# A change to a kernel

A Trainium2 kernel in raw Bass. Each change is traced through the code before it is run; then its result is given, and at the end why.

## The inputs

From the reference program:

~~~python
D_MODEL = 2048
BATCH = 1
SEQ = 256
DEPTH = 1
CHUNK = 64
Q_BLOCK = 128
MLA_HEADS = 8
MLA_Q_LORA = 512
MLA_KV_LORA = 256
MLA_NOPE = 128
MLA_ROPE = 64
MLA_V = 128
ROPE_THETA = 10000.0
FOX_HEADS = 8
FOX_HEAD_DIM = 128
D_FF = 4 * D_MODEL
EPS = 1e-6
OFF_CQ = 0
OFF_CKV = OFF_CQ + MLA_Q_LORA
OFF_KR = OFF_CKV + MLA_KV_LORA
OFF_FQ = OFF_KR + MLA_ROPE
OFF_FK = OFF_FQ + FOX_HEADS * FOX_HEAD_DIM
OFF_FV = OFF_FK + FOX_HEADS * FOX_HEAD_DIM
OFF_FF = OFF_FV + FOX_HEADS * FOX_HEAD_DIM
OFF_G = OFF_FF + FOX_HEADS
D_IN = OFF_G + 2 * D_MODEL
kernel_name = "hybrid_mla_fox_gated_block"
_drawn_inputs = setup_inputs
def setup_inputs(seed: int = 0) -> dict:
    key = jax.random.key(seed)
    ks = jax.random.split(key, 20)
    f32 = jnp.float32
    def w(k, shape, fan_in):
        return jax.random.normal(k, shape, f32) * (fan_in ** -0.5)
    def gain(k, shape):
        return 1.0 + 0.02 * jax.random.normal(k, shape, f32)
    return {
        "x": jax.random.normal(ks[0], (BATCH, SEQ, D_MODEL), f32),
        "attn_norm": gain(ks[1], (DEPTH, D_MODEL)),
        "w_in": w(ks[2], (DEPTH, D_MODEL, D_IN), D_MODEL),
        "fox_f_bias": jax.random.uniform(ks[3], (DEPTH, FOX_HEADS), f32, 1.0, 6.0),
        "q_norm": gain(ks[4], (DEPTH, MLA_Q_LORA)),
        "w_uq": w(ks[5], (DEPTH, MLA_Q_LORA, MLA_HEADS * (MLA_NOPE + MLA_ROPE)), MLA_Q_LORA),
        "kv_norm": gain(ks[6], (DEPTH, MLA_KV_LORA)),
        "w_ukv": w(ks[7], (DEPTH, MLA_KV_LORA, MLA_HEADS * (MLA_NOPE + MLA_V)), MLA_KV_LORA),
        "w_mla_branch": w(ks[8], (DEPTH, MLA_HEADS * MLA_V, D_MODEL), MLA_HEADS * MLA_V),
        "w_fox_branch": w(ks[9], (DEPTH, FOX_HEADS * FOX_HEAD_DIM, D_MODEL), FOX_HEADS * FOX_HEAD_DIM),
        "w_out": w(ks[10], (DEPTH, D_MODEL, D_MODEL), D_MODEL),
        "mlp_norm": gain(ks[11], (DEPTH, D_MODEL)),
        "w_up": w(ks[12], (DEPTH, D_MODEL, D_FF), D_MODEL),
        "w_down": w(ks[13], (DEPTH, D_FF, D_MODEL), D_FF),
        "final_norm": gain(ks[14], (D_MODEL,)),
    }
def setup_inputs(seed=0):
    import zlib
    import numpy as np
    out = dict(_drawn_inputs(seed))
    spreads = {}
    factors = {'attn_norm': 8.0, 'q_norm': 8.0, 'kv_norm': 8.0, 'mlp_norm': 9.471, 'final_norm': 7.739}
    for name, (base, spread) in spreads.items():
        noise = np.random.default_rng([zlib.crc32(name.encode()), seed]).standard_normal(out[name].shape)
        drawn = base * np.exp(spread * noise) if base else spread * noise
        out[name] = __import__('jax').numpy.asarray(drawn.astype(out[name].dtype))
    for name, factor in factors.items():
        out[name] = (out[name] * factor).astype(out[name].dtype)
    return out
~~~

## The kernel

This version passes the check below. Parts that the changes do not touch are left out, as marked.

~~~python
import math
from contextlib import ExitStack
import numpy as np
import concourse.bass as bass
from concourse import mybir
F32 = mybir.dt.float32
F32R = mybir.dt.float32r
ALU = mybir.AluOpType
ACT = mybir.ActivationFunctionType
AX = mybir.AxisListType
P = 128
D = 2048
T = 256
TB = T // P
CHUNK = 64
HEADS = 8
DH = 128
ROPE = 64
Q_LORA, KV_LORA = 512, 256
D_FF = 4 * D
ROPE_THETA = 10000.0
EPS = 1e-6
KT = D // P
KQ, KKV = Q_LORA // P, KV_LORA // P
OFF_CKV = Q_LORA
OFF_KR = OFF_CKV + KV_LORA
OFF_FQ = OFF_KR + ROPE
OFF_FK = OFF_FQ + HEADS * DH
OFF_FV = OFF_FK + HEADS * DH
OFF_FF = OFF_FV + HEADS * DH
OFF_G = OFF_FF + HEADS
SLABS, COLS = 4, 256
UNIT = SLABS * COLS
RING = 4
WARM_UPS = 7
MLP_PARTS = 2
# ... lines 37 to 40 left out
FF = ROPE
class Stage:
    def __init__(self, name, groups, units):
        self.name, self.groups, self.units = name, groups, units
        self.g0 = self.u0 = 0
# ... lines 46 to 67 left out
        s.g0, s.u0 = g, u
# ... lines 69 to 71 left out
STAGES, N_GROUPS, N_UNITS = make_stages()
S = {s.name: s for s in STAGES}
assert N_UNITS % RING == 0
def make_due():
    due = [[] for _ in range(N_UNITS)]
    for s in STAGES:
        lead = RING if s.units > 1 else RING - 1
        for g in range(s.groups):
            last = s.u0 + (g // 2 if s.units == 0.5 else (g + 1) * s.units - 1)
# ... lines 81 to 87 left out
C_SIN = C_COS + T
C_ONE = C_SIN + T
# ... lines 90 to 94 left out
C_COUNT = C_EPS + 1
# ... lines 96 to 106 left out
    for col, keep in ((C_MASK_FOX, p[None, :] <= p[:, None]),
                      (C_MASK_MLA, p[None, :] // CHUNK <= p[:, None] // CHUNK)):
# ... lines 109 to 128 left out
def program(nc, stream, x_t, consts, gains, out_t):
# ... lines 130 to 133 left out
    raw = at("raw", 0, RING, SLABS, COLS)
    hl = at("hl", 16 * kib, RING, SLABS, 2, COLS, dt=F32R)
    H = 48 * kib
    o_fox = at("o_fox", H, HEADS, 2, T, dt=F32R)
    resid = at("resid", H, KT, T)
    o = H + 16 * kib
    cst = at("cst", o, C_COUNT)
# ... lines 141 to 143 left out
    zsum = at("zsum", o + 13 * kib, 2, T)
# ... lines 145 to 149 left out
    assert C_COUNT * 4 <= 8 * kib and G_COUNT * 4 <= 512
    A = o + 25 * kib
# ... lines 152 to 154 left out
    v_mla = at("v_mla", A + 16 * kib, TB, HEADS * DH)
# ... lines 156 to 160 left out
    v_fox = at("v_fox", B + 16 * kib, TB, HEADS * DH)
    cq_hl = at("cq_hl", B + 24 * kib, KQ, 2, T, dt=F32R)
# ... lines 163 to 166 left out
    u_hl = at("u_hl", A, D_FF // P // MLP_PARTS, 2, T, dt=F32R)
    C = B + 32 * kib
    x_in = at("x_in", C, KT, T)
    gate = at("gate", C, 2 * KT, T)
    cq_z = at("cq_z", C, KQ, T)
    ckv_z = at("ckv_z", C + 4 * kib, KKV, T)
    cq_sq = at("cq_sq", C + 6 * kib, KQ, T)
    ckv_sq = at("ckv_sq", C + 10 * kib, KKV, T)
    cq_n = at("cq_n", C + 12 * kib, KQ, T)
    ckv_n = at("ckv_n", C + 16 * kib, KKV, T)
# ... lines 177 to 185 left out
    E = C + 32 * kib
    ckv_hl = at("ckv_hl", E, KKV, 2, T, dt=F32R)
# ... lines 188 to 191 left out
    std_col = at("std_col", E + 14 * kib, 5, TB)
    rstd_col = at("rstd_col", E + 14 * kib + 64, 5, TB)
    sq = at("sq", E + 15 * kib, 2, T)
    sq_sum = at("sq_sum", E + 17 * kib, 2, 2, T)
    assert sbuf0 + E + 21 * kib <= nc.sbuf_usable_end, (sbuf0 + E + 21 * kib, nc.sbuf_usable_end)
    ctx = ExitStack()
    with ctx:
        sem = lambda name: ctx.enter_context(nc.semaphore(name))
        bank = ctx.enter_context(nc.psum_tensor("bank", [P, 8, 512], F32))
        unit_loaded = [sem(f"unit_loaded{i}") for i in range(RING)]
        unit_hi = sem("unit_hi")
        unit_split = sem("unit_split")
        halves_used = sem("halves_used")
        group_low = sem("group_low")
        group_out = sem("group_out")
        consts_in = sem("consts_in")
        x_loaded = [sem(f"x_loaded{i}") for i in range(4)]
        X_LOADED = (32, 16, 16, 16)
        resid_in = sem("resid_in")
        zeroed = sem("zeroed")
# ... lines 212 to 217 stand in the diff
        rstd_col_done = sem("rstd_col_done")
        rstd_spread = sem("rstd_spread")
        rstd_ready = sem("rstd_ready")
        scaled = sem("scaled")
        normed = sem("normed")
        norm_hi = sem("norm_hi")
        norm_split = sem("norm_split")
        rope_ready = sem("rope_ready")
        pair_used = sem("pair_used")
# ... lines 227 to 233 left out
        prob_ready = sem("prob_ready")
        transposed = sem("transposed")
        prob_t_ready = sem("prob_t_ready")
        mixed = sem("mixed")
        o_hi = sem("o_hi")
        o_split = sem("o_split")
        gate_done = sem("gate_done")
        full_ready = sem("full_ready")
        full_hi = sem("full_hi")
# ... lines 243 to 248 stand in the diff
        resid_split = sem("resid_split")
        gain_done = sem("gain_done")
        final_done = sem("final_done")
        stored = sem("stored")
        vec_step = sem("vec_step")
        pool_step = sem("pool_step")
        qr_swapped = sem("qr_swapped")
        block = ctx.enter_context(nc.Block())
        FULL0 = {"y_mla": 0}
        for i in range(MLP_PARTS):
            FULL0[f"up{i}"] = S["y_mla"].groups + i * FF_GROUPS
        X_NORM, Q_NORM, KV_NORM, MLP_NORM, LAST_NORM = range(5)
        NORMED0 = {Q_NORM: 0, KV_NORM: KQ // 2}
        SPLIT0 = {Q_NORM: 0, KV_NORM: KQ}
        RESID0 = {"w_out": 0, "down0": S["w_out"].groups, "down1": 2 * S["w_out"].groups}
        OUT_PIECES = [slice(0, 1), *(slice(k, k + 2) for k in range(1, KT - 1, 2)), slice(KT - 1, KT)]
        FROM_X = ("cq", "ckv", "krff", "fq", "fk", "fv", "gates")
        SHORT0, SHORT_GROUPS = S["uq_nope"].g0, S["y_fox"].g0 - S["uq_nope"].g0
        def run(eng, stage, first, last, body):
            if 2 * stage.units % RING:
                for g in range(first, last):
                    body(g, g)
                return
            if (last - first) % 2:
                body(first, first)
                first += 1
            if last - first == 2:
                body(first, first)
                body(first + 1, first + 1)
            elif last > first:
                with eng.Fori(0, (last - first) // 2) as i:
                    body(i * 2 + first, first)
                    body(i * 2 + (first + 1), first + 1)
        def slots_of(stage, g, j):
            if stage.units == 0.5:
                return [(stage.u0 + g // 2, (stage.u0 + j // 2) % RING)]
            n = stage.units
            return [(g * n + (stage.u0 + k), (stage.u0 + j * n + k) % RING) for k in range(n)]
        def unit_index(stage, g, k):
            return stage.u0 + g // 2 if stage.units == 0.5 else stage.u0 + g * stage.units + k
        LOOP_FROM = {"fk": 2, "gates": 10, "y_mla": 3, "up0": 2}
        def walk(eng, split, take):
            for stage in STAGES:
                def turn(g, j, stage=stage):
                    if stage.units == 0.5 and j % 2:
                        return
                    for k in range(max(1, int(stage.units))):
# ... lines 296 to 298 left out
                first = LOOP_FROM.get(stage.name, 0)
                while first < stage.groups and any(
                        s is not stage for k in range(max(1, int(stage.units)))
                        for s, _ in DUE[unit_index(stage, first, k)]):
                    first += 1
                if stage.name in ("cq", "fq", "y_fox"):
                    first = stage.groups
                last = stage.groups - (2 if stage is STAGES[-1] else 0)
                for g in range(min(first, stage.groups)):
                    turn(g, g)
                if first < last:
                    run(eng, stage, first, last, turn)
                    first = last
                for g in range(first, stage.groups):
# ... lines 313 to 330 stand in the diff
        @block.sync
        def _(sp):
# ... lines 333 to 339 stand in the diff
                    sp.dma_start(raw[:, k], stream[bass.ds(turn * RING + k, 1)].rearrange("a p s c -> p (a s) c"))\
                      .then_inc(unit_loaded[k], 16)
            for i, tiles in enumerate(OUT_PIECES):
                sp.wait_ge(final_done, i + 1)
                sp.dma_start(out_t[:, tiles], final[:, tiles]).then_inc(stored, 16)
            sp.wait_ge(stored, 16 * len(OUT_PIECES))
        @block.gpsimd
        def _(pool):
            nc.gpsimd.memset(k_rope[:], 0.0).then_inc(zeroed, 1)
            for i in range(4):
                x4 = x_in[:, 4 * i:4 * i + 4]
                pool.wait_ge(x_loaded[i], X_LOADED[i])
                nc.gpsimd.tensor_tensor(x_sq[:, i], x4, x4, ALU.mult).then_inc(x_squared, 1)
                if i:
                    pool.wait_ge(x_squared, 2 * i)
                    nc.gpsimd.tensor_tensor(x_sq[:, 0], x_sq[:, 0], x_sq[:, i], ALU.add).then_inc(x_squared, 1)
            pool.wait_ge(x_squared, 7)
            nc.gpsimd.tensor_tensor(x_sq[:, 0, 0:2], x_sq[:, 0, 0:2], x_sq[:, 0, 2:4],
                                    ALU.add).then_inc(squares_ready, 1)
# ... lines 359 to 370 stand in the diff
            for g in range(S["y_fox"].groups):
                gs = slice(KT + 2 * g, KT + 2 * g + 2)
                pool.wait_ge(group_out, S["y_fox"].g0 + g + 1)
                nc.gpsimd.tensor_tensor(gate[:, gs], gate[:, gs], pair_sum[:, g % 2], ALU.mult).then_inc(pair_used, 1)
            pool.wait_ge(halves_used, halves_until(S["y_fox"], S["y_fox"].groups - 1))
            pool.dma_start(resid[:], x_t).then_inc(resid_in, 16)
            done = S["y_fox"].groups
            pool.wait_ge(pair_used, done)
            for g in range(S["y_mla"].groups):
                pool.wait_ge(group_out, S["y_mla"].g0 + g + 1)
                gs = slice(2 * g, 2 * g + 2)
                nc.gpsimd.tensor_tensor(gate[:, gs], gate[:, gs], pair_sum[:, g % 2], ALU.mult).then_inc(pair_used, 1)
# ... lines 383 to 385 left out
                nc.gpsimd.tensor_tensor(full[:, g % 2], gate[:, gs], gate[:, KT + 2 * g:KT + 2 * g + 2],
                                        ALU.add).then_inc(full_ready, 1)
        @block.tensor
        def _(pe):
            def norm_sum(norm, b, tiles):
                if norm == MLP_NORM:
                    pe.wait_ge(resid_summed, S["w_out"].groups)
                else:
                    pe.wait_ge(squares_ready, norm + 1)
                for tb in range(TB):
                    for i, tile in enumerate(tiles):
                        last = nc.tensor.matmul(bank[:, b, T + tb:T + tb + 1], tile[:, tb * P:tb * P + P],
# ... lines 398 to 410 stand in the diff
                for tb in range(TB):
                    last = nc.tensor.transpose(bank[:, b, tb * P:tb * P + P],
# ... lines 413 to 418 stand in the diff
                k = 0
                units = slots_of(stage, g, j)
                for ui, (n, slot) in enumerate(units):
                    pe.wait_ge(unit_split, n + 1)
                    slabs = range(SLABS)
                    if stage.units == 0.5:
# ... lines 425 to 437 stand in the diff
                                                     start=first, stop=False)
# ... lines 439 to 448 stand in the diff
                assert k == k_tiles
            def x_ready(ui):
                pe.wait_ge(x_split, ui + 1)
            def x_ready_then_sum(ui):
# ... lines 453 to 459 stand in the diff
                    spread(Q_NORM, 4)
                    spread(KV_NORM, 5)
            def resid_ready(ui):
                pe.wait_ge(resid_split, 2 * (ui + 1))
                if ui == 3:
                    norm_sum(MLP_NORM, 4, [sq_sum[:, 0, k] for k in range(2)])
            def spread_mlp(ui):
                if ui == 0:
                    spread(MLP_NORM, 4)
            def plain(stage, tile, k_tiles, first=0, last=None, **kw):
                last = stage.groups if last is None else last
                def body(g, j):
                    group(stage, g, j, lambda k: tile[:, k], k_tiles, **kw)
                run(pe, stage, first, last, body)
            def scores(i, branch):
# ... lines 475 to 481 left out
                for hh in range(2):
                    h = 2 * i + hh
                    for qs, ks, c0 in ((slice(0, P), slice(0, P), 0), (slice(P, T), slice(0, T), P)):
                        dst = bank[:, 4 + hh, c0:c0 + ks.stop]
                        if branch == "fox":
                            nc.tensor.matmul(dst, fq[:, h, qs], fk[:, h, ks], start=True, stop=False)
                            last = nc.tensor.matmul(dst, left[:, qs], right[:, hh, ks], start=False, stop=True)
                        else:
                            nc.tensor.matmul(dst, qn[:, h, qs], kn[:, h, ks], start=True, stop=False)
                            last = nc.tensor.matmul(dst, qr[:, i, qs], k_rope[:, hh, ks], start=False, stop=True)
                last.then_inc(scored, 1)
            def transposes(i, branch):
                done = i + 4 * (branch == "mla")
                pe.wait_ge(prob_ready, done + 1)
                if done:
                    pe.wait_ge(o_split, done)
                for hh in range(2):
                    for piece in range(3):
                        last = nc.tensor.transpose(bank[:, 6 + hh, piece * P:piece * P + P],
                                                   prob[:, hh, piece], cst[:, C_IDENT:C_IDENT + P])
                last.then_inc(transposed, 1)
            def mix(i, branch):
                v = v_fox if branch == "fox" else v_mla
                if i == 0 and branch == "fox":
                    pe.wait_ge(scaled, S["fv"].g0 + S["fv"].groups)
                elif i == 0:
                    pe.wait_ge(group_out, S["ukv_v"].g0 + S["ukv_v"].groups)
                pe.wait_ge(prob_t_ready, i + 4 * (branch == "mla") + 1)
                for hh in range(2):
                    cs = slice((2 * i + hh) * DH, (2 * i + hh + 1) * DH)
                    nc.tensor.matmul(bank[:, 6, hh * T:hh * T + T], v[:, 0, cs],
                                     prob_t[:, hh, 0:2].rearrange("p b q -> p (b q)"), start=True, stop=False)
                    last = nc.tensor.matmul(bank[:, 6, hh * T + P:hh * T + T], v[:, 1, cs],
                                            prob_t[:, hh, 2], start=False, stop=True)
                last.then_inc(mixed, 1)
# ... lines 517 to 523 left out
                            scores(g // 2 + 1, branch)
                    else:
                        mix(g // 2, branch)
            pe.wait_ge(zeroed, 1)
            for _ in range(WARM_UPS):
                nc.tensor.matmul(bank[:, 7, 0:T], k_rope[:, 0, 0:P], k_rope[:, 1], start=True, stop=True)
            plain(S["cq"], x_hl, KT, last=1, ready=x_ready)
            plain(S["cq"], x_hl, KT, first=1, ready=x_ready_then_sum)
            plain(S["ckv"], x_hl, KT)
# ... lines 533 to 540 stand in the diff
            plain(S["fv"], x_hl, KT, values=True)
            pe.wait_ge(scaled, S["fk"].g0 + S["fk"].groups)
            attend(S["gates"], x_hl, KT, "fox")
            plain(S["gates"], x_hl, KT, first=8)
            pe.wait_ge(norm_split, KQ + KKV)
            plain(S["uq_nope"], cq_hl, KQ)
            plain(S["uq_rope"], cq_hl, KQ)
            plain(S["ukv_k"], ckv_hl, KKV)
            plain(S["ukv_v"], ckv_hl, KKV, values=True)
            pe.wait_ge(group_out, S["ukv_v"].g0 + 1)
            pe.wait_ge(o_split, HEADS // 2)
            attend(S["y_fox"], o_fox, HEADS, "mla")
            def mla_ready(ui):
                pe.wait_ge(o_split, HEADS // 2 + 2 * (ui + 1))
            plain(S["y_mla"], o_mla, HEADS, ready=mla_ready)
            def merged_ready(ui):
                pe.wait_ge(full_split, 2 * (ui + 1))
            plain(S["w_out"], m_hl, KT, ready=merged_ready)
            for i in range(MLP_PARTS):
                up = S[f"up{i}"]
                if i == 0:
                    plain(up, hn_hl, KT, last=1, ready=resid_ready)
                    plain(up, hn_hl, KT, first=1, last=2, ready=spread_mlp)
                    plain(up, hn_hl, KT, first=2)
                else:
# ... lines 566 to 572 stand in the diff
        def _(act):
            def unit_to_hi(n, slot):
                act.wait_ge(unit_loaded[slot], (n - slot) * (16 // RING) + 16)
                if not isinstance(n, int) or n >= RING:
                    units_free(n)
                nc.scalar.activation(hl[:, slot, :, 0], raw[:, slot], ACT.Copy).then_inc(unit_hi, 1)
            def units_free(n):
                act.wait_ge(halves_used, n * 2 - 2 * (RING - 1))
            def low_half(stage, g, j):
                b0 = pair_of(stage, j)
                act.wait_ge(halves_used, halves_until(stage, g))
                if stage.g0 + j >= 2:
                    act.wait_ge(group_out, g + (stage.g0 - 1))
                scale = {"fq": FOX_SCALE, "uq_nope": MLA_SCALE, "uq_rope": MLA_SCALE}.get(stage.name, 1.0)
                n = 1 if stage.name == "krff" else 2
                nc.scalar.activation(part[:, (stage.g0 + j) % 2, 0:n], bank[:, b0:b0 + n, T:], ACT.Copy,
                                     scale=scale).then_inc(group_low, 1)
            def root(norm, b, d):
                act.wait_ge(squares_summed, norm + 1)
                sums = bank[:, 6:8, 0] if norm == LAST_NORM else bank[:, b, T:T + TB]
                nc.scalar.activation(std_col[:, norm], sums, ACT.Sqrt, scale=1.0 / d,
                                     bias=cst[:, C_EPS:C_EPS + 1]).then_inc(std_done, 1)
            def square_resid(stage, g):
                act.wait_ge(resid_done, g + (RESID0[stage.name] + 1))
                nc.scalar.activation(sq[:], resid[:, bass.ds(2 * g, 2)], ACT.Square).then_inc(resid_squared, 1)
            def resid_gain(g, dst, gcol, done):
                for b in range(2):
                    nc.scalar.activation(dst(bass.ds(2 * g + b, 1)), resid[:, bass.ds(2 * g + b, 1)], ACT.Copy,
                                         scale=gain[:, bass.ds(2 * g + (gcol + b), 1)]).then_inc(done, 1)
            def norm_his(norm, kt, src, dst, gcol):
                for k in range(kt):
                    if k % 2 == 0:
                        act.wait_ge(normed, NORMED0[norm] + k // 2 + 1)
                    nc.scalar.activation(dst[:, k, 0], src[:, k], ACT.Copy,
# ... lines 607 to 610 left out
            def exps(i):
                act.wait_ge(max_ready, i + 1)
                for hh in range(2):
                    for q, piece in ((0, slice(0, 1)), (1, slice(1, 3))):
# ... lines 615 to 618 left out
            def prob_t_copy(i):
                act.wait_ge(transposed, i + 1)
                nc.scalar.activation(prob_t[:], bank[:, 6:8, 0:3 * P].rearrange("p b (k q) -> p b k q", k=3),
                                     ACT.Copy).then_inc(prob_t_ready, 1)
            def out_hi(i):
# ... lines 624 to 626 left out
                nc.scalar.activation(dst[:, h:h + 2, 0], bank[:, 6].rearrange("p (h t) -> p h t", h=2),
# ... lines 628 to 637 left out
            def value_hi(stage, g, j, dst):
                f = g + FULL0[stage.name]
                if stage.name != "y_mla":
                    act.wait_ge(relu_ready, f + (1 - FULL0["up0"]))
                    nc.scalar.activation(full[:, j % 2], relu[:], ACT.Square).then_inc(full_ready, 1)
# ... lines 643 to 645 left out
            def split(stage, g, j, k):
                if stage.name == "cq" and g == 0:
                    act.wait_ge(x_loaded[k], X_LOADED[k])
                    for i in range(4 * k, 4 * k + 4):
                        nc.scalar.activation(x_hl[:, i, 0], x_in[:, i], ACT.Copy,
                                             scale=gain[:, G_ATTN + i:G_ATTN + i + 1]).then_inc(x_hi, 1)
                elif stage.name == "cq" and k == 3:
                    act.wait_ge(consts_in, 16)
                    root(X_NORM, 4, D)
# ... lines 655 to 668 stand in the diff
                elif name == "fq" and g == 1:
                    norm_his(Q_NORM, KQ, cq_n, cq_hl, G_Q)
                elif name == "fq" and g == 2:
                    norm_his(KV_NORM, KKV, ckv_n, ckv_hl, G_KV)
                elif name == "fk" and g == 0:
                    act.wait_ge(ff_abs, 1)
                    nc.scalar.activation(ff_c[FF:], ff_b[FF:], ACT.Exp, scale=-1.0).then_inc(ff_exp, 1)
                    act.wait_ge(ff_exp, 1)
                    nc.scalar.activation(ff_b[FF:], ff_c[FF:], ACT.Ln,
                                         bias=cst[FF:, C_ONE:C_ONE + 1]).then_inc(ff_ln, 1)
                elif name == "fv" and j == stage.groups - 1:
# ... lines 680 to 682 left out
                elif name == "gates":
                    act.wait_ge(scaled, g + stage.g0)
# ... lines 685 to 687 left out
                elif name == "uq_nope" and g == 0:
                    act.wait_ge(scaled, S["gates"].g0 + S["gates"].groups)
                    sigmoids(S["gates"].groups - 1)
                elif name == "ukv_v" and g == stage.groups - 1:
# ... lines 692 to 694 left out
                elif name == "y_mla":
                    if j:
                        value_hi(stage, g - 1, j - 1, m_hl)
                    if j == stage.groups - 1:
                        value_hi(stage, g, j, m_hl)
                elif name == "w_out":
                    square_resid(stage, g)
                    resid_gain(g, lambda k: hn_hl[:, k, 0], G_MLP, resid_hi)
                elif name.startswith("up"):
                    value_hi(stage, g, j, u_hl)
                elif name == "down1":
# ... lines 706 to 712 stand in the diff
        @block.vector
        def _(dve):
            steps = [0]
            def then_wait(ins):
                steps[0] += 1
                ins.then_inc(vec_step, 1)
                dve.wait_ge(vec_step, steps[0])
            def unit_to_lo(n, slot):
                dve.wait_ge(unit_hi, n + 1)
                nc.vector.tensor_tensor(hl[:, slot, :, 1], raw[:, slot], hl[:, slot, :, 0].bitcast(F32),
                                        ALU.subtract).then_inc(unit_split, 1)
            def high_half(stage, g, j):
                b0 = pair_of(stage, j)
                dve.wait_ge(group_low, g + (stage.g0 + 1))
                low, name = part[:, (stage.g0 + j) % 2], stage.name
                merging = {"y_fox": 0, "y_mla": S["y_fox"].groups}.get(name)
                if merging is not None and merging + j >= 2:
                    dve.wait_ge(pair_used, g + (merging - 1))
                two = bass.ds(2 * g, 2)
                dst = {"cq": lambda: cq_z[:, two], "ckv": lambda: ckv_z[:, two],
                       "krff": lambda: kr_z[:], "fq": lambda: fq[:, two], "fk": lambda: fk[:, two],
                       "fv": lambda: v_fox[:, :, bass.ds(COLS * g, COLS)], "gates": lambda: gate[:, two],
                       "uq_nope": lambda: qn[:, two], "uq_rope": lambda: qr_z[:, g],
                       "ukv_k": lambda: kn[:, two],
                       "ukv_v": lambda: v_mla[:, :, bass.ds(COLS * g, COLS)]}.get(name, lambda: zsum[:] if merging is None else pair_sum[:, j % 2])()
                high, total = bank[:, b0:b0 + 2, 0:T], zsum[:]
                if name == "krff":
                    high, low, total = bank[:, b0, 0:T], low[:, 0], zsum[:, 0]
# ... lines 741 to 743 left out
                if name in ("fq", "uq_nope", "uq_rope"):
                    scale = FOX_SCALE if name == "fq" else MLA_SCALE
                    ins = nc.vector.scalar_tensor_tensor(dst, high, scale, low, ALU.mult, ALU.add)
                else:
                    ins = nc.vector.tensor_tensor(dst, high, low, ALU.add)
                ins.then_inc(group_out, 1)
# ... lines 750 to 752 left out
                if name == "fv":
                    for tb in range(TB):
                        ins = nc.vector.tensor_scalar(v_fox[:, tb, bass.ds(COLS * g, COLS)], zsum[:, tb],
                                                      rstd_col[:, X_NORM, tb:tb + 1], None, ALU.mult)
                elif name == "krff":
                    ins = nc.vector.tensor_tensor(final_dst, total, rstd[:, X_NORM], ALU.mult)
                else:
                    ins = nc.vector.tensor_tensor(final_dst, total, rstd_both(X_NORM), ALU.mult)
                ins.then_inc(scaled, 1)
                dve.wait_ge(scaled, g + (stage.g0 + 1))
# ... lines 763 to 767 left out
            def take_rstd(norm):
                dve.wait_ge(rstd_spread, norm + 1)
                nc.vector.tensor_copy(rstd[:, norm], bank[:, 5 if norm == KV_NORM else 4, 0:T])\
                  .then_inc(rstd_ready, 1)
                dve.wait_ge(rstd_ready, norm + 1)
            def summed(stage, g):
                dve.wait_ge(group_out, g + (stage.g0 + 1))
            def norm(norm, kt, src, tmp, dst, gcol):
                take_rstd(norm)
                for j in range(kt // 2):
                    nc.vector.tensor_tensor(tmp[:, 2 * j:2 * j + 2], src[:, 2 * j:2 * j + 2], rstd_both(norm),
                                            ALU.mult).then_inc(normed, 1)
                dve.wait_ge(normed, NORMED0[norm] + kt // 2)
                for k in range(kt):
                    dve.wait_ge(norm_hi, SPLIT0[norm] + k + 1)
                    nc.vector.scalar_tensor_tensor(dst[:, k, 1], tmp[:, k], gain[:, gcol + k:gcol + k + 1],
                                                   dst[:, k, 0].bitcast(F32), ALU.mult,
                                                   ALU.subtract).then_inc(norm_split, 1)
            def sum_resid_squares(stage, g, i):
                n = g + (RESID0[stage.name] - (i * S["down0"].groups) + 1)
                dve.wait_ge(resid_squared, n)
                nc.vector.tensor_tensor(sq_sum[:, i], sq_sum[:, i], sq[:], ALU.add).then_inc(resid_summed, 1)
                dve.wait_ge(resid_summed, n)
# ... lines 791 to 794 left out
            def rotate_keys():
                r = slice(0, ROPE)
                then_wait(swap_halves(kr_swap, kr_z, ROPE))
                then_wait(nc.vector.tensor_tensor(kr_swap[r], kr_swap[r], cst[r, C_SIN:C_SIN + T], ALU.mult))
                then_wait(nc.vector.tensor_tensor(kr_z[r], kr_z[r], cst[r, C_COS:C_COS + T], ALU.mult))
                then_wait(nc.vector.tensor_tensor(k_rope[r, 0], kr_z[r], kr_swap[r], ALU.add))
                nc.vector.tensor_copy(k_rope[ROPE:, 1], k_rope[r, 0]).then_inc(rope_ready, 1)
            def forget_logits():
                f = slice(FF, P)
                then_wait(nc.vector.tensor_scalar(ff_a[f], kr_z[f], gain[f, G_FBIAS:G_FBIAS + 1], None, ALU.add))
                then_wait(nc.vector.scalar_tensor_tensor(ff_b[f], ff_a[f], -1.0, ff_a[f], ALU.mult, ALU.max))
                nc.vector.tensor_scalar(ff_a[f], ff_a[f], 0.0, None, ALU.min).then_inc(ff_abs, 1)
                dve.wait_ge(ff_abs, 1)
            def forget_sums():
                f = slice(FF, P)
                dve.wait_ge(ff_ln, 1)
                then_wait(nc.vector.tensor_tensor(ff_a[f], ff_a[f], ff_b[f], ALU.subtract))
                then_wait(nc.vector.tensor_tensor_scan(ff_c[f], cst[f, C_ONE:C_ONE + 1].broadcast_to([P - FF, T]), ff_a[f], 0.0,
                                                       ALU.mult, ALU.add))
                then_wait(nc.vector.tensor_copy(ff_hi[f], ff_c[f]))
                hi = ff_hi[f].bitcast(F32)
                nc.vector.tensor_tensor(ff_b[f], ff_c[f], hi, ALU.subtract)
                then_wait(nc.vector.tensor_scalar(ff_a[f], hi, cst[f, C_PART:C_PART + 1], None, ALU.mult))
                then_wait(nc.vector.scalar_tensor_tensor(ff_c[f], ff_b[f], cst[f, C_PART + 1:C_PART + 2], ff_a[f],
                                                         ALU.mult, ALU.add))
                then_wait(nc.vector.tensor_scalar(left[f], ff_c[f], cst[f, C_LEFT:C_LEFT + 1],
                                                  cst[f, C_LEFT + 1:C_LEFT + 2], ALU.mult, ALU.add))
            def bias_factor(i):
                f = slice(FF, P)
                if i:
                    dve.wait_ge(scored, i)
                for hh in range(2):
                    h = 2 * i + hh
                    ins = nc.vector.tensor_scalar(right[f, hh], ff_c[f], cst[f, C_RIGHT_M + h:C_RIGHT_M + h + 1],
                                                  cst[f, C_RIGHT_N + h:C_RIGHT_N + h + 1], ALU.mult, ALU.add)
                ins.then_inc(bias_ready, 1)
            def maxima(i):
                dve.wait_ge(scored, i + 1)
                c = C_MASK_FOX if i < 4 else C_MASK_MLA
                mask = cst[:, c:c + 3 * P].unsqueeze(1).broadcast_to([P, 2, 3 * P])
                then_wait(nc.vector.tensor_tensor(prob[:].rearrange("p h k q -> p h (k q)"), bank[:, 4:6, 0:3 * P],
                                                  mask, ALU.add))
                nc.vector.tensor_reduce(cols[:, 0, 0:2], prob[:, :, 0], AX.X, ALU.max)
                then_wait(nc.vector.tensor_reduce(cols[:, 0, 2:4], prob[:, :, 1:3].rearrange("p h k q -> p h (k q)"),
                                                  AX.X, ALU.max))
                nc.vector.tensor_scalar(cols[:, 1], cols[:, 0], -1.0, None, ALU.mult).then_inc(max_ready, 1)
                if i < 3:
                    bias_factor(i + 1)
            def normalize(i):
                dve.wait_ge(exp_done, 4 * (i + 1))
                then_wait(nc.vector.reciprocal(cols[:, 3], cols[:, 2]))
                for hh in range(2):
                    for q, piece in ((0, slice(0, 1)), (1, slice(1, 3))):
                        c = 2 * q + hh
                        ins = nc.vector.tensor_scalar(prob[:, hh, piece], prob[:, hh, piece],
                                                      cols[:, 3, c:c + 1], None, ALU.mult)
                ins.then_inc(prob_ready, 1)
            def out_lo(i):
# ... lines 853 to 855 left out
                nc.vector.tensor_tensor(dst[:, h:h + 2, 1], bank[:, 6].rearrange("p (h t) -> p h t", h=2),
                                        dst[:, h:h + 2, 0].bitcast(F32), ALU.subtract).then_inc(o_split, 1)
# ... lines 858 to 876 left out
            def add_resid(stage, g):
                summed(stage, g)
                two = bass.ds(2 * g, 2)
                nc.vector.tensor_tensor(resid[:, two], resid[:, two], zsum[:], ALU.add).then_inc(resid_done, 1)
                dve.wait_ge(resid_done, g + (RESID0[stage.name] + 1))
                if stage.name == "w_out":
                    for b in range(2):
                        one = bass.ds(2 * g + b, 1)
                        dve.wait_ge(resid_hi, g * 2 + (b + 1))
                        ins = nc.vector.scalar_tensor_tensor(
                            hn_hl[:, one, 1], resid[:, one], gain[:, bass.ds(2 * g + (G_MLP + b), 1)],
                            hn_hl[:, one, 0].bitcast(F32), ALU.mult, ALU.subtract)
                    ins.then_inc(resid_split, 1)
                    sum_resid_squares(stage, g, 0)
                elif stage.name == "down1":
# ... lines 892 to 903 stand in the diff
                nc.vector.scalar_tensor_tensor(relu[:], zsum[:], 0.0, rstd_both(MLP_NORM), ALU.max,
                                               ALU.mult).then_inc(relu_ready, 1)
                dve.wait_ge(relu_ready, f + (1 - FULL0["up0"]))
                value_lo(stage, g, j, u_hl)
            def split(stage, g, j, k):
                if stage.name == "cq" and g == 0:
                    for i in range(4 * k, 4 * k + 4):
                        dve.wait_ge(x_hi, i + 1)
                        ins = nc.vector.scalar_tensor_tensor(
                            x_hl[:, i, 1], x_in[:, i], gain[:, G_ATTN + i:G_ATTN + i + 1],
                            x_hl[:, i, 0].bitcast(F32), ALU.mult, ALU.subtract)
                    ins.then_inc(x_split, 1)
                elif stage.name == "cq" and k == 3:
# ... lines 917 to 920 left out
            def take(stage, g, j):
                name = stage.name
                if name == "cq" and g == 0:
                    take_rstd(X_NORM)
                elif name == "w_out" and j == 0:
                    dve.wait_ge(resid_in, 16)
                if stage is STAGES[-1] and j == stage.groups - 1:
# ... lines 928 to 930 left out
                if name == "krff":
                    dve.wait_ge(consts_in, 16)
                    dve.wait_ge(zeroed, 4)
                    rotate_keys()
                elif name == "fq" and g == 0:
                    reciprocal_rms(Q_NORM)
                    reciprocal_rms(KV_NORM)
                elif name == "fq" and g == 1:
                    norm(Q_NORM, KQ, cq_z, cq_n, cq_hl, G_Q)
                elif name == "fq" and g == 2:
                    norm(KV_NORM, KKV, ckv_z, ckv_n, ckv_hl, G_KV)
# ... lines 942 to 946 left out
                elif name == "fv" and j == stage.groups - 1:
# ... lines 948 to 952 left out
                elif name == "ukv_v" and g == stage.groups - 1:
# ... lines 954 to 956 left out
                elif name == "y_mla":
                    if j:
                        value_lo(stage, g - 1, j - 1, m_hl)
                    if j == stage.groups - 1:
                        value_lo(stage, g, j, m_hl)
                elif name in RESID0:
# ... lines 963 to 970 left out
            for tiles in OUT_PIECES:
                dve.wait_ge(gain_done, tiles.stop)
                n = tiles.stop - tiles.start
                nc.vector.tensor_tensor(final[:, tiles], final_gain[:, tiles],
                                        bank[:, 5, 0:T].unsqueeze(1).broadcast_to([P, n, T]),
                                        ALU.mult).then_inc(final_done, 1)
def pack_stream(w_in, w_uq, w_ukv, w_mla_branch, w_fox_branch, w_out, w_up, w_down):
    stream = np.empty((N_UNITS, P, SLABS, COLS), w_in.dtype)
    at = [0]
    def columns(w, k_first=0, k_count=None):
        k_count = w.shape[0] // P if k_count is None else k_count
        w = w[k_first * P:(k_first + k_count) * P]
        groups = w.shape[1] // COLS
        units = (k_count // SLABS) * groups
        v = w.reshape(k_count // SLABS, SLABS, P, groups, COLS)
        stream[at[0]:at[0] + units] = v.transpose(3, 0, 2, 1, 4).reshape(units, P, SLABS, COLS)
        at[0] += units
    def half_units(w):
        v = w.reshape(2, P, w.shape[1] // COLS // 2, 2, COLS)
        units = w.shape[1] // COLS // 2
# ... lines 991 to 994 left out
    narrow = np.concatenate([w_in[:, OFF_KR:OFF_FQ]] + (P - FF) // HEADS * [w_in[:, OFF_FF:OFF_G]], axis=1)
# ... lines 996 to 998 left out
    for first in (OFF_FQ, OFF_FK, OFF_FV):
# ... lines 1000 to 1025 left out
    for col, g in ((G_ATTN, a(attn_norm)[0]), (G_Q, a(q_norm)[0]), (G_KV, a(kv_norm)[0]),
                   (G_MLP, a(mlp_norm)[0]), (G_FINAL, a(final_norm))):
# ... lines 1028 to 1038 left out
~~~

## The check

Each version is built for the chip and then run in the instruction-level simulator with its race detector on. The run must end, and the outputs must be finite and agree with the reference within bounds. A version can fail by a data race, a semaphore race, a deadlock, NaN or inf, wrong values, a read of memory that it has not written, or a refusal by the build. The simulator fills memory that was never written with NaN and refuses most reads of bytes that still belong to an earlier tile.

## Change 1, to the kernel above

~~~diff
--- before.py
+++ after.py
@@ -212,6 +212,7 @@
         x_hi = sem("x_hi")
         x_split = sem("x_split")
         x_squared = sem("x_squared")
+        qkv_squared = sem("qkv_squared")
         squares_ready = sem("squares_ready")
         squares_summed = sem("squares_summed")
         std_done = sem("std_done")
@@ -243,6 +244,7 @@
         full_split = sem("full_split")
         relu_ready = sem("relu_ready")
         resid_done = sem("resid_done")
+        last_done = sem("last_done")
         resid_squared = sem("resid_squared")
         resid_summed = sem("resid_summed")
         resid_hi = sem("resid_hi")
@@ -313,18 +315,20 @@
                     turn(g, g)
         def pair_of(stage, j):
             n = stage.g0 + j - SHORT0
-            if 0 <= n < SHORT_GROUPS:
+            if 0 <= n < 4:
+                return (4, 6, 0, 2)[n]
+            if 4 <= n < SHORT_GROUPS:
                 return 2 * (n % 4)
             return 2 * ((stage.g0 + j) % 2)
-        assert pair_of(S['ukv_v'], 0) == 4
         def wait_for_banks(pe, stage, g, j):
             n = stage.g0 + j - SHORT0
-            if 2 <= n < 4:
+            if 0 <= n < 2:
                 pe.wait_ge(o_split, HEADS // 2)
-            elif 4 <= n < SHORT_GROUPS:
+            elif n in (2, 3) or 6 <= n < SHORT_GROUPS:
                 pe.wait_ge(group_out, g + (stage.g0 - 3))
             elif stage.g0 + j >= 2:
                 pe.wait_ge(group_out, g + (stage.g0 - 1))
+        assert pair_of(S['ukv_v'], 0) == 4
         def halves_until(stage, g):
             halves = int(2 * stage.units)
             return g * halves + (int(2 * stage.u0) + halves)
@@ -333,7 +337,6 @@
             for n in range(RING):
                 sp.dma_start(x_in[:, 4 * n:4 * n + 4], x_t[:, 4 * n:4 * n + 4]).then_inc(x_loaded[n], 16)
                 sp.dma_start(raw[:, n], stream[n]).then_inc(unit_loaded[n], 16)
-            sp.dma_start(cst[:], consts).then_inc(consts_in, 16)
             with sp.Fori(1, N_UNITS // RING) as turn:
                 for k in range(RING):
                     sp.wait_ge(unit_split, turn * RING + (k + 1 - RING))
@@ -359,12 +362,18 @@
             nc.gpsimd.memset(sq_sum[:], 0.0).then_inc(zeroed, 1)
             nc.gpsimd.memset(left[:].bitcast(F32), 0.0).then_inc(zeroed, 1)
             nc.gpsimd.memset(right[:].bitcast(F32), 0.0).then_inc(zeroed, 1)
+            pool.wait_ge(qkv_squared, 1)
+            nc.gpsimd.tensor_tensor(cq_sq[:, 0:2], cq_sq[:, 0:2], cq_sq[:, 2:4], ALU.add).then_inc(pool_step, 1)
+            pool.wait_ge(pool_step, 1)
+            nc.gpsimd.tensor_tensor(cq_sq[:, 0], cq_sq[:, 0], cq_sq[:, 1], ALU.add).then_inc(squares_ready, 1)
+            pool.wait_ge(qkv_squared, 2)
+            nc.gpsimd.tensor_tensor(ckv_sq[:, 0], ckv_sq[:, 0], ckv_sq[:, 1], ALU.add).then_inc(squares_ready, 1)
             for g in range(2):
                 pool.wait_ge(qr_swapped, g + 1)
                 table = lambda c: cst[:, c:c + T].unsqueeze(1).broadcast_to([P, 2, T])
                 nc.gpsimd.tensor_tensor(qr_swap[:, g], qr_swap[:, g], table(C_SIN), ALU.mult).then_inc(pool_step, 1)
                 nc.gpsimd.tensor_tensor(qr_z[:, g], qr_z[:, g], table(C_COS), ALU.mult).then_inc(pool_step, 1)
-                pool.wait_ge(pool_step, 2 * (g + 1))
+                pool.wait_ge(pool_step, 2 * (g + 1) + 1)
                 nc.gpsimd.tensor_tensor(qr[:, 2 * g:2 * g + 2], qr_z[:, g], qr_swap[:, g],
                                         ALU.add).then_inc(rope_ready, 1)
             pool.wait_ge(gate_done, S["gates"].groups)
@@ -398,13 +407,12 @@
                                                 cst[:, C_ONE:C_ONE + 1], start=i == 0, stop=i == len(tiles) - 1)
                 last.then_inc(squares_summed, 1)
             def last_norm_sum():
-                for src, n in ((sq_sum[:, 1], 1), (sq, 0)):
-                    pe.wait_ge(resid_summed, 2 * S["w_out"].groups - n)
-                    for i in range(2):
-                        for tb in range(TB):
-                            last = nc.tensor.matmul(bank[:, 6 + tb, 0:1], src[:, i, tb * P:tb * P + P],
-                                                    cst[:, C_ONE:C_ONE + 1], start=n == 1 and i == 0,
-                                                    stop=n == 0 and i == 1)
+                tiles = [sq_sum[:, 1, 0], sq_sum[:, 1, 1], sq[:, 0], sq[:, 1]]
+                for i, tile in enumerate(tiles):
+                    pe.wait_ge(resid_summed, 2 * S["w_out"].groups - 1 + max(0, i - 1))
+                    for tb in range(TB):
+                        last = nc.tensor.matmul(bank[:, 6 + tb, 0:1], tile[:, tb * P:tb * P + P],
+                                                cst[:, C_ONE:C_ONE + 1], start=i == 0, stop=i == len(tiles) - 1)
                 last.then_inc(squares_summed, 1)
             def spread(norm, b):
                 pe.wait_ge(rstd_col_done, norm + 1)
@@ -413,6 +421,10 @@
                                                rstd_col[:, norm, tb:tb + 1].broadcast_to([P, P]),
                                                cst[:, C_IDENT:C_IDENT + P])
                 last.then_inc(rstd_spread, 1)
+            def product(ps, slot, s, col, x, first, end):
+                nc.tensor.matmul(ps, hl[:, slot, s, 0, col:col + P], x.rearrange("p h t -> p (h t)"),
+                                 start=first, stop=False)
+                return nc.tensor.matmul(ps[:, T:], hl[:, slot, s, 1, col:col + P], x[:, 0], start=False, stop=end)
             def group(stage, g, j, moving, k_tiles, values=False, narrow=False, ready=None):
                 b0 = pair_of(stage, j)
                 wait_for_banks(pe, stage, g, j)
@@ -425,13 +437,19 @@
                         slabs = range(2 * (j % 2), 2 * (j % 2) + 2)
                     if ready is not None:
                         ready(ui)
+                    if stage is STAGES[-1] and j == stage.groups - 1 and ui == len(units) - 1:
+                        for b in range(2):
+                            for s in slabs:
+                                last = product(bank[:, b0 + b], slot, s, P * b, moving(k + s), False, s == SLABS - 1)
+                            last.then_inc(halves_used, 1)
+                        k += SLABS
+                        continue
                     for s in slabs:
                         for sub in range(2 if narrow else 1):
                             x = moving(k)
                             first, end = k == 0, k == k_tiles - 1
                             for b in range(1 if narrow else 2):
                                 ps = bank[:, b0 + b]
-                                at_ = P * (sub if narrow else b)
                                 if values:
                                     tok = slice(b * P, b * P + P)
                                     nc.tensor.matmul(ps, x[:, 0, tok], hl[:, slot, s].rearrange("p h c -> p (h c)"),
@@ -439,10 +457,7 @@
                                     last = nc.tensor.matmul(ps[:, T:], x[:, 1, tok], hl[:, slot, s, 0],
                                                             start=False, stop=end)
                                 else:
-                                    nc.tensor.matmul(ps, hl[:, slot, s, 0, at_:at_ + P],
-                                                     x.rearrange("p h t -> p (h t)"), start=first, stop=False)
-                                    last = nc.tensor.matmul(ps[:, T:], hl[:, slot, s, 1, at_:at_ + P], x[:, 0],
-                                                            start=False, stop=end)
+                                    last = product(ps, slot, s, P * (sub if narrow else b), x, first, end)
                             k += 1
                         if s % 2:
                             last.then_inc(halves_used, 1)
@@ -453,7 +468,7 @@
                 if ui == 1:
                     pe.wait_ge(consts_in, 16)
                     norm_sum(X_NORM, 4, [x_sq[:, 0, k] for k in range(2)])
-                elif ui == 3:
+                elif ui == 2:
                     spread(X_NORM, 4)
             def spread_q_kv(ui):
                 if ui == 3:
@@ -533,8 +548,8 @@
             plain(S["krff"], x_hl, KT, narrow=True)
             plain(S["fq"], x_hl, KT, last=1)
             pe.wait_ge(rstd_ready, X_NORM + 1)
-            norm_sum(Q_NORM, 4, [cq_sq[:, k] for k in range(KQ)])
-            norm_sum(KV_NORM, 5, [ckv_sq[:, k] for k in range(KKV)])
+            norm_sum(Q_NORM, 4, [cq_sq[:, 0]])
+            norm_sum(KV_NORM, 5, [ckv_sq[:, 0]])
             plain(S["fq"], x_hl, KT, first=1, last=2, ready=spread_q_kv)
             plain(S["fq"], x_hl, KT, first=2)
             plain(S["fk"], x_hl, KT)
@@ -566,7 +581,10 @@
                     plain(up, hn_hl, KT)
                 def hidden_ready(ui, base=FULL0[f"up{i}"]):
                     pe.wait_ge(full_split, base + 2 * (ui + 1))
-                plain(S[f"down{i}"], u_hl, D_FF // P // MLP_PARTS, ready=hidden_ready)
+                down = S[f"down{i}"]
+                tail = 2 if down is STAGES[-1] else 0
+                plain(down, u_hl, D_FF // P // MLP_PARTS, last=down.groups - tail, ready=hidden_ready)
+                plain(down, u_hl, D_FF // P // MLP_PARTS, first=down.groups - tail)
             last_norm_sum()
             spread(LAST_NORM, 5)
         @block.scalar
@@ -655,14 +673,16 @@
                 elif stage.name == "up0" and j == 1 and k == 2:
                     root(MLP_NORM, 4, D)
                 unit_to_hi(*slots_of(stage, g, j)[k])
+                if stage.name == "cq" and g == 0 and k == 3:
+                    act.dma_start(cst[:], consts).then_inc(consts_in, 16)
             def take(stage, g, j):
                 name = stage.name
                 if stage is not STAGES[-1] or j < stage.groups - 1:
                     low_half(stage, g, j)
                 if name == "ckv":
                     act.wait_ge(scaled, S["krff"].g0)
-                    nc.scalar.activation(cq_sq[:], cq_z[:], ACT.Square).then_inc(squares_ready, 1)
-                    nc.scalar.activation(ckv_sq[:], ckv_z[:], ACT.Square).then_inc(squares_ready, 1)
+                    nc.scalar.activation(cq_sq[:], cq_z[:], ACT.Square).then_inc(qkv_squared, 1)
+                    nc.scalar.activation(ckv_sq[:], ckv_z[:], ACT.Square).then_inc(qkv_squared, 1)
                 elif name == "fq" and g == 0:
                     root(Q_NORM, 4, Q_LORA)
                     root(KV_NORM, 5, KV_LORA)
@@ -706,7 +726,7 @@
                     if j < stage.groups - 1:
                         square_resid(stage, g)
                     else:
-                        act.wait_ge(resid_done, RESID0[name] + g + 1)
+                        act.wait_ge(last_done, 2)
                     resid_gain(g, lambda k: final_gain[:, k], G_FINAL, gain_done)
             walk(act, split, take)
             root(LAST_NORM, 4, D)
@@ -892,12 +912,14 @@
                     sum_resid_squares(stage, g, 1)
             def last_resid(stage, g):
                 b0 = pair_of(stage, g)
-                two = slice(2 * g, 2 * g + 2)
-                dve.wait_ge(halves_used, halves_until(stage, g))
-                then_wait(nc.vector.tensor_tensor(zsum[:], bank[:, b0:b0 + 2, 0:T], resid[:, two], ALU.add))
-                nc.vector.tensor_tensor(resid[:, two], zsum[:], bank[:, b0:b0 + 2, T:], ALU.add).then_inc(resid_done, 1)
-                dve.wait_ge(resid_done, RESID0[stage.name] + g + 1)
-                nc.vector.tensor_tensor(sq[:], resid[:, two], resid[:, two], ALU.mult).then_inc(resid_summed, 1)
+                for b in range(2):
+                    k = 2 * g + b
+                    dve.wait_ge(halves_used, 2 * N_UNITS - 1 + b)
+                    then_wait(nc.vector.tensor_tensor(zsum[:, b], bank[:, b0 + b, 0:T], resid[:, k], ALU.add))
+                    nc.vector.tensor_tensor(resid[:, k], zsum[:, b], bank[:, b0 + b, T:],
+                                            ALU.add).then_inc(last_done, 1)
+                    dve.wait_ge(last_done, b + 1)
+                    nc.vector.tensor_tensor(sq[:, b], resid[:, k], resid[:, k], ALU.mult).then_inc(resid_summed, 1)
             def hidden(stage, g, j):
                 summed(stage, g)
                 f = g + FULL0[stage.name]
~~~

### Trace

1. Hunks in order.
- Two new semaphores, `qkv_squared` and `last_done`.
- `pair_of` and `wait_for_banks`: PSUM banks of the first four short groups, and their waits.
- The `cst` DMA leaves SP.
- Pool: sums over `cq_sq` and `ckv_sq`, and `pool_step` moves by one.
- `last_norm_sum`: one wait per tile, over `sq_sum` and `sq`.
- `product`, and a bank-major order for the last unit in `group`.
- `spread(X_NORM, 4)` moves from ui 3 to ui 2.
- Q and KV `norm_sum` take one tile each.
- The last two groups of the last down stage are issued separately.
- ACT: the `cst` DMA, increments of `qkv_squared`, a wait on `last_done`.
- `last_resid` works one bank at a time.

2. Banks. Groups before the short ones: cq 2, ckv 1, krff 1, fq/fk/fv 4 each, gates 16, so `SHORT0` = 32. Short groups are 4+2+4+4 = 14. New pairs for n = 0..13: 4, 6, 0, 2, 0, 2, 4, 6, 0, 2, 4, 6, 0, 2. The moved assert has n = 10, pair 4, and holds. The dependence on j is not parity-only, but for units 1 and 0.5 `2 * stage.units % RING` is 2 and 1, so `run` unrolls with real j.

3. Is each pair free before reuse? With G the absolute group:
- n=2 (G 34, banks 0-1) waits `group_out` >= 31, so G 30, the last user of pair 0, is out.
- n=3 waits 32, so G 31 (pair 2) is out.
- n=4 (G 36) must follow n=2 (G 34), which needs 35. It falls to the last branch, G-1 = 35.
- n=5 needs 36 and gets 36.
- n=6 (G 38, bank 4) must follow G 32, which needs 33, and waits 35. n=7 needs 34, gets 36.
- n=8 must follow G 36, which needs 37, and gets 37. Later n keep period four.
- y_fox at G 46 (pair 0) follows G 44, needing 45 and getting G-1 = 45.

No reuse is unguarded.

4. n=0 and n=1 take banks 4-7, which fox attention used. Both wait `o_split` >= 4. `out_lo(3)` reads bank 6 after `mixed`. `mix` waited `prob_t_ready`, hence the ACT read of banks 6-7, and the `maxima(3)` read of banks 4-5 lies earlier in that chain. The order is complete.

5. Can the earlier `o_split` wait, now at G 32 rather than G 34, deadlock? The DVE line that calls `out_lo(3)` is left out. If it stood after the take of G 32, PE and DVE would wait on each other. Printed evidence points the other way: `attend(S["gates"], ...)` ends with mix(3) at g=7, `transposes` ties each pair to the one before, and `LOOP_FROM` unrolls gates up to turn 10, where pair-specific work can sit. A residual doubt remains.

6. Do the new `group_out` waits stall the ring? `lead` is 4 for gates and 3 for one-unit stages, so gates 31 is taken in the turn of uq unit 3. Splitting that unit needs gates' last unit consumed, which PE has done; n=3 can proceed. n=4 needs n=2 taken, in the turn of uq unit 5; splitting unit 5 needs only uq unit 1. n=5 needs n=3 taken at unit 6, whose slot needs uq unit 2. No cycle.

7. `cst` from ACT after unit 3. First users: PE at ui 1, `pe.wait_ge(consts_in, 16)`; ACT `root(X_NORM)` after its own wait; DVE at krff after its wait. Pool reads the tables only after `qr_swapped`, which DVE raises past krff. cq is fully unrolled in `walk`, so g and k are plain integers and the DMA is issued once, giving 16. The Trainium skill's DMA page lists ACT as an HWDGE issuer, so a plain load there is legal.

8. `spread(X_NORM, 4)` at ui 2. It needs `rstd_col_done` >= 1, from DVE's reciprocal behind ACT's `root` in the split of unit 7. That split needs `squares_summed`, posted at ui 1, and no consumption of unit 6; unit 7's slot needs `halves_used` >= 14-6 = 8, units 0-3. DVE's reciprocal (left out) sits in the same split. DVE's `take_rstd` must already have followed that split, because it waits on the spread. Bank 4's sums were read by ACT before the spread writes, through `std_done` and `rstd_col_done`. It proceeds.

9. Pool squares. ACT writes all four `cq_sq` tiles, then `qkv_squared` 1. The first add covers tiles 0-1 with 2-3; the second waits `pool_step` 1, which the skill's GPSIMD page would ask for only across cores. `squares_ready` goes 1 (x), 2, 3, matching `norm + 1` for Q and KV. All three increments are Pool's. With one tile, start and stop are both true at i=0. The operands are SBUF fp32, legal for GpSimd. Later `gate` overlays these bytes from C+6 KiB, but DVE writes it behind PE groups issued after PE waited for 3.

10. `pool_step`: 1, then 3 and 5. The waits `2 * (g + 1) + 1` are 3 and 5. Lines 383-385 are left out; a further use there cannot be seen, and the printed handling there counts `pair_used`. The four `zeroed` increments stay ahead of the new waits, so krff is not held.

11. Last group. down1 has 32 tiles, 8 units; `run(6, 8)` gives body(6,6) and body(7,7), so j = 7 is reached with integers. Groups 0-5 loop three times; the later call has no `ready`, but PE has already waited for every `full_split` value. For down0 tail is 0, and `run(8, 8)` emits nothing. After seven units k = 28; slabs use `moving(28..31)`, then k = 32 passes the assert. Both banks already hold sums, so start False accumulates. The increments come after all of bank b0, then all of b0+1: `halves_used` is 2N-1, then 2N.

12. `last_resid` waits 2N-1+b, so b=0 reads bank b0 while PE writes only b0+1: different banks, no collision. The skill's tensor page has matmuls completing in program order, so the final increment covers the earlier ones. Each `tensor_tensor` has at most one PSUM input. zsum goes through `then_wait`, resid through `last_done` b+1.

13. Does losing the last `resid_done` strand a waiter? ACT's final wait is replaced by `last_done` 2, before `resid_gain` reads both columns. `square_resid` waits stop at group 6. None is stranded.

14. `last_norm_sum`: `resid_summed` is 8 from w_out, 7 from down1, then 2, total 17. Waits: 15, 15, 16, 17. sq[:,0] is read at 16 while DVE writes sq[:,1]. Old sq was consumed by DVE at 15 before the overwrite. Banks 6 and 7 each hold one accumulation, so starts do not clear each other.

15. Weighing: no fault found. The riskiest new access is the n=0 write into bank 4, closed by `pe.wait_ge(o_split, HEADS // 2)`, with deadlock through the unseen `out_lo(3)` as the remaining risk. The expectation is a pass.

Verdict before the run: it passes the check (chance of passing: 90 in 100).

### Result

The version passed the check.

## Why change 1 passed

A near version failed with a data race:

~~~text
PsumBankConflict: PSUM bank conflict (core 0): Activation READ(bank) and the earlier PE WRITE(bank) both use PSUM bank 0, partitions 0-31, and nothing orders them: the earlier instruction is PE instruction #2175 and engine Activation is only synchronized with PE instructions through #2157.
Prior Instruction I-2068 :  PE Matmult out=[dt.float32@bank_set+256:[[4096, 128], [1, 256]]] in=[dt.float32r@cq_hl_72_set:[[2048, 128], [1, 256]], dt.float32r@hl_50_set+4352:[[8192, 128], [1, 128]]] start_tensor_calc=False stop_tensor_calc=False tile_size=(128, 128) tile_position=(0, 0) 
[cut]
~~~

From that version to this one:

~~~diff
--- before.py
+++ after.py
@@ -330,12 +330,4 @@
                 pe.wait_ge(group_out, g + (stage.g0 - 1))
         assert pair_of(S['ukv_v'], 0) == 4
-        def wait_for_banks(pe, stage, g, j):
-            n = stage.g0 + j - SHORT0
-            if 2 <= n < 4:
-                pe.wait_ge(o_split, HEADS // 2)
-            elif 4 <= n < SHORT_GROUPS:
-                pe.wait_ge(group_out, g + (stage.g0 - 3))
-            elif stage.g0 + j >= 2:
-                pe.wait_ge(group_out, g + (stage.g0 - 1))
         def halves_until(stage, g):
             halves = int(2 * stage.units)
~~~

The place most easily broken is the reuse of PSUM banks 0-1 four short groups in. The new `return (4, 6, 0, 2)[n]` gives pair 0 to n=2 (G 34), and `return 2 * (n % 4)` gives it again to n=4 (G 36), only two groups later. ACT's `low_half` and DVE's `high_half` of G 34 must finish first, so `group_out` must reach 35. The new `wait_for_banks` sends n=4 to `pe.wait_ge(group_out, g + (stage.g0 - 1))`, which is 35.

The near version repeats the old definition after the new one, so Python keeps the old. Its `elif 4 <= n < SHORT_GROUPS` branch waits only for 33. The message fits: Activation reads bank 0 against a PE write whose moving operand is `cq_hl`, at `bank_set+256`, the upper half of bank 0. The pair is likely the G 34 low half and n=4's second matmul: 2175 - 2157 = 18, which is the 16 matmuls of n=3 plus two.

In the earlier passing kernel the same wait sufficed, because pair 0 last belonged to n=0 (G 32), which needs 33. The rule that two engines must not be in one bank and quadrant unordered comes from the message and the PSUM skill page, which agree.

On a chip. No chip run of this version is shown, and a pass in the simulator leaves that open.

The trace in hindsight. The forecast was right. Step 3 decided it: it recounts n=4 as needing 35 and getting 35, exactly what the near version lacks. Step 5 rested on left-out lines, where `out_lo(3)` is called, and on a guess from `LOOP_FROM`; the pass settles that no deadlock arises there in the simulator. Step 8 leaned on the unseen reciprocal and step 10 on left-out Pool lines. Step 15 named the n=0 write to bank 4 as riskiest; the near run failed at bank 0, likely on n=4, which step 3 had already closed.

To carry over. When a change remaps accumulator banks over a run of groups, recompute for each group which earlier group last held its bank and compare that with the wait that is actually in force, including whether a later definition of the same name replaces it.
